# A change to a kernel

A Trainium2 kernel in raw Bass. Each change is traced through the code before it is run; then its result is given, and at the end why.

## The inputs

From the reference program:

~~~python
D_MODEL = 2048
BATCH = 1
SEQ = 1024
DEPTH = 1
DEC_BATCH = 8
DEC_SEQ = 8
PAST_LEN = 1024
PAGE_SIZE = 128
HEAD_DIM = 128
DIL_PAIRS = ((128, 1), (512, 4), (2048, 16))
N_GROUPS_A = len(DIL_PAIRS)
HEADS_PER_GROUP_A = 4
N_QH_A = N_GROUPS_A * HEADS_PER_GROUP_A
N_KVH_A = HEADS_PER_GROUP_A
WIDTH_A = HEADS_PER_GROUP_A * HEAD_DIM
WINDOW_MAX = 2048
N_QH_B = 8
N_KVH_B = 2
WIDTH_B = N_QH_B * HEAD_DIM
N_IDX_HEADS = 4
IDX_DIM = 64
TOPK_MAX = 256
BLOCK = 128
ROPE_THETA = 10000.0
EPS = 1e-6
SPLIT_SIZES = (N_QH_A * HEAD_DIM, N_KVH_A * HEAD_DIM, N_KVH_A * HEAD_DIM, WIDTH_A,
               N_QH_B * HEAD_DIM, N_KVH_B * HEAD_DIM, N_KVH_B * HEAD_DIM, WIDTH_B,
               N_IDX_HEADS * IDX_DIM, IDX_DIM, N_IDX_HEADS, D_MODEL, D_MODEL)
D_IN = sum(SPLIT_SIZES)
kernel_name = 'hybrid_dilated_dsa_gated_decode_step'
_drawn_inputs = setup_inputs
def setup_inputs(seed: int = 0) -> dict:
    key = jax.random.key(seed)
    ks = jax.random.split(key, 20)
    n_pages = PAST_LEN // PAGE_SIZE
    n_pool = (5 * DEC_BATCH * n_pages + 3) // 4
    win_buf = min(WINDOW_MAX, PAST_LEN)
    def nrm(k, shape, s=1.0):
        return s * jax.random.normal(k, shape, jnp.float32)
    page_table = jax.random.permutation(ks[7], n_pool)[: DEC_BATCH * n_pages].reshape(DEC_BATCH, n_pages).astype(jnp.int32)
    return {
        'x_prompt': nrm(ks[0], (BATCH, SEQ, D_MODEL)),
        'x_sample': nrm(ks[1], (DEC_BATCH, DEC_SEQ, D_MODEL)),
        'cache_win_k': nrm(ks[2], (DEPTH, DEC_BATCH, win_buf, N_KVH_A, HEAD_DIM)),
        'cache_win_v': nrm(ks[3], (DEPTH, DEC_BATCH, win_buf, N_KVH_A, HEAD_DIM)),
        'cache_k': nrm(ks[4], (DEPTH, n_pool, PAGE_SIZE, N_KVH_B, HEAD_DIM)),
        'cache_v': nrm(ks[5], (DEPTH, n_pool, PAGE_SIZE, N_KVH_B, HEAD_DIM)),
        'cache_idx_k': nrm(ks[6], (DEPTH, n_pool, PAGE_SIZE, IDX_DIM)),
        'page_table': page_table,
        'c_prompt': nrm(ks[8], (BATCH, D_MODEL)),
        'c_sample': nrm(ks[9], (DEC_BATCH, D_MODEL)),
        'g_norm': 1.0 + nrm(ks[10], (DEPTH, D_MODEL), 0.02),
        'w_ada': nrm(ks[11], (DEPTH, D_MODEL, 3 * D_MODEL), D_MODEL ** -0.5),
        'b_ada': nrm(ks[12], (DEPTH, 3 * D_MODEL), 0.02),
        'w_in': nrm(ks[13], (DEPTH, D_MODEL, D_IN), D_MODEL ** -0.5),
        'w_pa': nrm(ks[14], (DEPTH, WIDTH_A, D_MODEL), WIDTH_A ** -0.5),
        'w_pb': nrm(ks[15], (DEPTH, WIDTH_B, D_MODEL), WIDTH_B ** -0.5),
        'w_out': nrm(ks[16], (DEPTH, D_MODEL, D_MODEL), D_MODEL ** -0.5),
        'g_final': 1.0 + nrm(ks[17], (D_MODEL,), 0.02),
    }
def setup_inputs(seed=0):
    import zlib
    import numpy as np
    out = dict(_drawn_inputs(seed))
    spreads = {}
    factors = {'g_norm': 3.166, 'g_final': 2.826}
    for name, (base, spread) in spreads.items():
        noise = np.random.default_rng([zlib.crc32(name.encode()), seed]).standard_normal(out[name].shape)
        drawn = base * np.exp(spread * noise) if base else spread * noise
        out[name] = __import__('jax').numpy.asarray(drawn.astype(out[name].dtype))
    for name, factor in factors.items():
        out[name] = (out[name] * factor).astype(out[name].dtype)
    return out
~~~

## The kernel

This version passes the check below. Parts that the changes do not touch are left out, as marked.

~~~python
from contextlib import ExitStack
import numpy as np
import concourse.bass as bass
from concourse import mybir
F32 = mybir.dt.float32
F32R = mybir.dt.float32r
BF16 = mybir.dt.bfloat16
I32 = mybir.dt.int32
ALU = mybir.AluOpType
ACT = mybir.ActivationFunctionType
AX = mybir.AxisListType.X
P = 128
D = 2048
KT = D // P
SEQ = 1024
# ... lines 16 to 19 left out
TT = QT + 1
# ... lines 21 to 24 left out
HA, HB, KVB, GRP = 4, 8, 2, 3
# ... lines 26 to 52 left out
        half = dim // 2
# ... lines 54 to 98 left out
def need(eng, sem, value):
    if not (isinstance(value, int) and value <= 0):
        eng.wait_ge(sem, value)
def decode_step(nc, ins, outs, scr):
    ctx = ExitStack()
    with ctx:
# ... lines 105 to 107 left out
        def sem(name):
            return ctx.enter_context(nc.semaphore(name))
        banks = ctx.enter_context(nc.psum_tensor("banks", [P, 8, 512], F32))
# ... lines 111 to 224 left out
        def split_hi(act, t, par, width=P):
# ... lines 226 to 231 left out
            nc.scalar.copy(w_hi[:, par, :, 0:width], raw[:, :, 0:width]).then_inc(w_hi_set, 1)
# ... lines 233 to 311 left out
        def leave_rotated(dve, t, par, earlier, rotated, half, rows=P, plain=0, between=None):
# ... lines 313 to 346 left out
        ROT_ALL = 3 * N_IDX + sum(6 * run[1] for run in RUNS if run[2] == "rot")
# ... lines 348 to 367 left out
        p_t = at("p_t", [P, 2, SEQ], F32, A0 + 112128)
# ... lines 369 to 376 left out
        k_hi = at("k_hi", [P, KVB, SEQ], F32R, A0 + 165888)
        k_lo = at("k_lo", [P, KVB, TOK], F32R, A0 + HA * TOK * 4)
        q_hi = at("q_hi", [P, 2, 2, P], F32R, A0 + 205824)
        q_lo = [at(f"q_lo{i}", [P, HB, P], F32R, A0 + off + HA * P * 4) for i, off in enumerate((53760, 76288))]
        k_tok = at("k_tok", [P, TT, VW], F32, A0 + 135936)
        ki_tok = at("ki_tok", [P, TT, ID], F32, A0 + 163584)
        mask_f = at("mask_f", [P, 4 * P], F32, A0 + 182272)
        CW4 = SEQ // 2
        q_class = [[at(f"q_class{i}{j}", [P, 2, 2, CW4], F32, A0 + off) for j, off in enumerate(offs)]
                   for i, offs in enumerate(((53760, 174080), (76288, 84480)))]
        v_class = [at(f"v_class{i}", [P, CLS, HA * HD], F32, A0 + off) for i, off in enumerate((165888, 184320))]
        NM12, L12, UW = HA * HD, HA * HD + HA, HA * HD + 2 * HA
        c_row = [at(f"c_row{i}", [P, UW], F32, A0 + off) for i, off in enumerate((107008, 109088, 66048))]
        c_tok = [at(f"c_tok{i}", [P, UW], F32, A0 + off) for i, off in
                 enumerate((201088, 203168, 192512, 194592, 201088, 203168, 96768, 98848))]
        k_class = [at(f"k_class{i}", [P, CLS, 2 * P], F32, A0 + off) for i, off in
                   enumerate((61952, 102912, 130304, 192512))]
        by_class = lambda ap: ap.rearrange("p (u c) -> p c u", c=CLS)
        KV_PARTS = ((0, 2 * P), (2 * P, 5 * P), (5 * P, TOK))
        kv_landed = [sem(f"kv_landed{i}") for i in range(len(KV_PARTS))]
        h_freed = sem("h_freed")
        k_hi_set = sem("k_hi_set")
        k_lo_set = sem("k_lo_set")
        q_hi_set = sem("q_hi_set")
        q_lo_set = sem("q_lo_set")
        kv_turned = sem("kv_turned")
        kv_act = sem("kv_act")
        kv_dve = sem("kv_dve")
        kv_stored = sem("kv_stored")
        mask_cast = sem("mask_cast")
        q_landed = [sem(f"q_landed{i}") for i in range(2)]
        keep_landed = sem("keep_landed")
        keep_cast = sem("keep_cast")
        s_done = sem("s_done")
        mx_set = sem("mx_set")
        nmx_set = sem("nmx_set")
        exp_done = sem("exp_done")
# ... lines 414 to 422 stand in the diff
        o_out = sem("o_out")
        att_stored = [sem(f"att_stored{i}") for i in range(2)]
        class_q_landed, CLASS_Q0 = x_landed[0:2], 16 * TT // 3
        class_scored, CLASS_SCORED0 = score_done, 7 * IH
        class_nm_set, CLASS_NM0 = relu_set, 7 * IH
        class_exp, CLASS_EXP0 = acc_step, 7 * IH
        class_added, CLASS_ADDED0 = acc_set, 7
        class_turned, CLASS_TURNED0 = x_turned_bank, 4 * TT
        class_t_out, CLASS_T_OUT0 = x_copied, 4 * TT
        class_pv, CLASS_PV0 = x_scaled, TT
        class_u_out, CLASS_U_OUT0 = x_rstd, TT
        class_v_turned, CLASS_V0 = x_root, TT
        class_v_dve, CLASS_V_DVE0 = x_ssum, TT
        class_v_act, CLASS_V_ACT0 = gmod_set, KT // 2
        class_stored, CLASS_STORED0 = ada_landed, (96, 80, 80)
        c_landed, C_LANDED0 = (x_landed[2], w_aside_landed), (16 * TT // 3, 16)
        class_keys, CLASS_KEYS0 = lo_set, KT
        part_exp, PART_EXP0 = h_set, KT
        part_summed, PART_SUMMED0 = hs_mul, KT
        part_set, PART_SET0 = hi_set, KT
        JOBS = []
        for i in range(QT):
            for a in range(HA):
                JOBS += [("A", i, a), ("B", i, 2 * a), ("B", i, 2 * a + 1)]
        NJ = len(JOBS)
        PER = HA + HB
        blocks_of = lambda n: min(2, JOBS[n][1] + 1) if JOBS[n][0] == "A" else JOBS[n][1] + 1
        width_of = lambda n: blocks_of(n) * P
        CLASS_JOBS = [(half, c, a) for half in range(2) for c in range(CLS) for a in range(HA)]
# ... lines 452 to 478 stand in the diff
        aside = lambda x: 3 * x + LAG + 4 < PER * SMALL
        ot_bank = lambda x: 5 if aside(x) else O_BANK
        pv_bank = lambda n: 2 if n % 2 and n + LAG + 3 < PER * SMALL else O_BANK
        LAST_TWO = max(n for n in range(NJ) if pv_bank(n) == 2)
        LAST_ASIDE = max(x for x in range(NJ // 3) if aside(x))
        LATE = 6
        RING = (1, 5, 2, 7, 6)
        def turned_bank(t, kind):
            return RING[(4 * (t - LATE) + kind) % 5] if t >= LATE else 4 * (t % 2) + kind
        def flat(bank, rows, width):
            return banks[0:rows, bank:bank + (width + 511) // 512, :].rearrange("p b n -> p (b n)")[:, 0:width]
        def columns_stored(eng):
            eng.wait_ge(col_stored[0], 16 * ((N_PROJ - N_IDX) // 2))
            eng.wait_ge(col_stored[1], 16 * ((N_PROJ - N_IDX) // 2))
        def store_keys_values(sp, part):
            sp.wait_ge(kv_act, 2 * TT)
            sp.wait_ge(kv_dve, 3 * TT)
            for src, cols, big, small in ((k_tok, (0, 512), "win_k_prompt", "win_k_sample"),
                                          (v_tok, (0, 512), "win_v_prompt", "win_v_sample"),
                                          (k_tok, (512, 768), "k_prompt", "k_sample"),
                                          (v_tok, (512, 768), "v_prompt", "v_sample"),
                                          (ki_tok, (0, ID), "idx_k_prompt", "idx_k_sample"))[part]:
                a, b = cols
                sp.dma_start(flat_rows(outs[big]).rearrange("(t p) n -> p t n", p=P), src[:, 0:QT, a:b])\
                    .then_inc(kv_stored, 16)
                sp.dma_start(flat_rows(outs[small]), src[0:SMP, QT, a:b]).then_inc(kv_stored, 16)
        K_PART = lambda x: slice(x * 2 * P, (x + 1) * 2 * P)
        SPLIT = 2
        K_HI_STEPS = {13: 1, 16: 2, 19: 3, 22: 0}
        K_LO_STEPS = {13: 1, 16: 2, 19: 3, 24: 0}
        def q_pair(x):
            i, a = x // HA, x % HA
            return i, slice(2 * a, 2 * a + 2), q_tile[i % 2][:, HA + 2 * a:HA + 2 * a + 2, :]
        def sp_attention(sp):
            proj = scr["proj"]
            rows = scr["merged"].rearrange("k p n -> (k p) n")
            def load_class(half):
                for part in range(2):
                    for g in range(2):
                        first = T_QA + (g + 1) * HA + 2 * part
                        sp.dma_start(q_class[half][part][:, g],
                                     proj[first:first + 2, :, half * CW4:(half + 1) * CW4].rearrange("m p n -> p m n"))\
# ... lines 521 to 554 left out
            for x in range(2 * CLS):
                store_class(x)
                if x == CLS:
                    sp.wait_ge(class_scored, CLASS_SCORED0 + NC // 2)
# ... lines 559 to 563 left out
            def store_outputs(i):
                sp.wait_ge(ot_out, HA * (i + 1))
# ... lines 566 to 569 left out
            for i in range(QT):
                need(sp, s_done, PER * (i - 1))
                if i == 1:
                    sp.wait_ge(kv_turned, TT)
                    sp.wait_ge(class_scored, CLASS_SCORED0 + NC)
# ... lines 575 to 584 left out
                if 2 <= i < QT - 2:
                    sp.wait_ge(o_out, PER * (i - 1 if i < SMALL else SMALL))
# ... lines 587 to 594 left out
            sp.wait_ge(s_done, PER * (QT - 1))
# ... lines 596 to 599 left out
        def act_attention(act):
            nc.scalar.activation(ssum[:, 15:16], epst[:], ACT.Exp)
            def turned_a(t):
                rows = ROWS_OF(t)
                act.wait_ge(kv_turned, t + 1)
                nc.scalar.copy(k_tok[0:rows, t, 0:HA * HD], banks[0:rows, turned_bank(t, 0), :]).then_inc(kv_act, 1)
                nc.scalar.copy(v_tok[0:rows, t, 0:HA * HD], banks[0:rows, turned_bank(t, 1), :]).then_inc(kv_act, 1)
            for t in range(LATE):
                turned_a(t)
            def queries_hi(x):
# ... lines 610 to 612 left out
                nc.scalar.copy(q_hi[:, x % 2], raw).then_inc(q_hi_set, 1)
            def class_weights_out(m):
# ... lines 615 to 617 left out
                    act.wait_ge(class_pv, CLASS_PV0 + m - 1)
                nc.scalar.copy(p_t[:, m % 2, 0:n], banks[:, C_TURN(m), 0:n]).then_inc(class_t_out, 1)
            for y in range(NC):
                half, c, a = CLASS_JOBS[y]
                x, w = y // HA, 2 * (half + 1) * P
                if y >= C_LAG:
                    class_weights_out(y - C_LAG)
                if y == 2:
                    columns_stored(act)
                    act.wait_ge(mask_stored, 16 * len(PICKS))
                act.wait_ge(class_nm_set, CLASS_NM0 + y + 1)
                if y >= 3:
                    act.wait_ge(class_turned, CLASS_TURNED0 + y - 2)
                if x >= 3 and a == 0:
                    act.wait_ge(class_stored[x % 3], CLASS_STORED0[x % 3] + 16 * (x // 3))
                nc.scalar.activation(p_small[y % 3][:, 0:w], banks[:, C_BANK[y % 3], 0:w], ACT.Exp,
                                     bias=c_row[x % 3][:, NM12 + a:NM12 + a + 1], scale=-1.0,
                                     accum_out=c_row[x % 3][:, L12 + a:L12 + a + 1]).then_inc(class_exp, 1)
                if y < TT - LATE:
                    turned_a(LATE + y)
                if y in V_STEPS:
                    z = 2 * (y - C_LAG) + 1
                    act.wait_ge(class_v_turned, CLASS_V0 + z + 1)
                    nc.scalar.copy(v_class[z // CLS][:, z % CLS, :], banks[:, V_BANK[z % 2], :]).then_inc(class_v_act, 1)
            for n in range(NJ + LAG):
                m = n - LAG
                if n < C_LAG:
                    class_weights_out(NC - C_LAG + n)
                if n % 3 == 0 and SPLIT * HA <= n // 3 + 1 < NJ // 3:
                    queries_hi(n // 3 + 1)
                if n in K_HI_STEPS:
                    part = K_PART(K_HI_STEPS[n])
                    act.wait_ge(class_pv, CLASS_PV0 + NC)
                    nc.scalar.copy(k_hi[:, :, part], k_t[:, HA:, part]).then_inc(k_hi_set, 1)
                if 0 <= m < NJ and blocks_of(m) <= 4:
                    act.wait_ge(t_done, use_no["w", m, 0] + 1)
                    if m < 2:
# ... lines 655 to 665 stand in the diff
                    if n < 2:
                        act.wait_ge(class_turned, CLASS_TURNED0 + NC - 1 + n)
                    need(act, t_done, 0 if n < 3 else last_use(n - 3) + 1)
                    nc.scalar.activation(p_of(n)[:, 0:width_of(n)], flat(s_bank(n), P, width_of(n)), ACT.Exp,
                                         bias=nmx[:, n:n + 1], scale=-1.0 if in_place(n) else SCALE,
                                         accum_out=lsum[:, n:n + 1]).then_inc(exp_done, 1)
                    if kind == "A":
                        nc.scalar.activation(mx[:, n:n + 1], c_tok[i][:, NM12 + h:NM12 + h + 1], ACT.Exp,
                                             bias=nmx[:, n:n + 1], scale=-1.0).then_inc(part_exp, 1)
            act_sample(act)
        def last_use(n):
            return use_no["w", n, 1] if blocks_of(n) > 4 else use_no["w", n, 0]
        def flat_rows(ap):
            return ap.rearrange("l b t n -> (l b t) n" if len(ap.shape) == 4 else "l b t h d -> (l b t) (h d)")
        def pool_attention(pool):
            def cast_keep(i):
                pool.wait_ge(keep_landed, 16 * (i - 1))
                need(pool, nmx_set, PER * (i - 1))
                nc.gpsimd.tensor_copy(keep_b[:, i % 2, 0:(i + 1) * P], keep_f[:, 0:(i + 1) * P]).then_inc(keep_cast, 1)
            pool.wait_ge(small_in, 96)
            pool.wait_ge(kv_turned, 1)
            nc.gpsimd.tensor_copy(mask_b[:], mask_f[:]).then_inc(mask_cast, 1)
            def queries_lo(x):
                i, heads, raw = q_pair(x)
                pool.wait_ge(q_hi_set, x - SPLIT * HA + 1)
                nc.gpsimd.tensor_tensor(q_lo[i % 2][:, heads, :], raw, q_hi[:, x % 2], ALU.subtract).then_inc(q_lo_set, 1)
            def keys_in_class(a, half):
                part = slice(half * P, (half + 1) * P)
                for x in range(2 + half):
                    pool.wait_ge(kv_landed[x], 5 * 16)
                if a == HA - 1:
                    columns_stored(pool)
                nc.gpsimd.tensor_copy(k_class[a][:, :, part], by_class(k_t[:, a, 0:SEQ])[:, :, part])\
                    .then_inc(class_keys, 1)
            for a in range(HA):
                keys_in_class(a, 0)
            for y in range(NC):
# ... lines 703 to 708 left out
            def part_sum(n):
                _, i, a = JOBS[n]
# ... lines 711 to 722 left out
            for n in range(NJ):
                kind, i, _ = JOBS[n]
                if n % 3 == 0 and n:
                    part_scaled(n // 3 - 1)
                if n in K_LO_STEPS:
                    part = K_PART(K_LO_STEPS[n])
                    pool.wait_ge(k_hi_set, list(K_LO_STEPS).index(n) + 1)
                    if K_LO_STEPS[n] == 0:
                        pool.wait_ge(s_done, PER * SPLIT)
                    nc.gpsimd.tensor_tensor(k_lo[:, :, part], k_t[:, HA:, part], k_hi[:, :, part], ALU.subtract)\
                        .then_inc(k_lo_set, 1)
                if n % 3 == 0 and SPLIT * HA <= n // 3 + 1 < NJ // 3:
# ... lines 735 to 737 left out
                if n % PER == 4 and 2 <= i + 1 < QT:
                    cast_keep(i + 1)
                if i == 5 and n % PER in (3, 6, 9):
                    pool.wait_ge(o_out, PER * SMALL)
                    cast_sample_mask(pool, n % PER // 3 - 1)
            part_scaled(NJ // 3 - 1)
            pool_sample(pool)
        def dve_attention(dve):
# ... lines 746 to 753 left out
            def turned_out(x):
# ... lines 755 to 757 left out
                dve.wait_ge(ot_done, x + 1)
                nc.vector.tensor_copy(o_t[i % 2][:, a, :], banks[:, ot_bank(x), P:2 * P])
                nc.vector.tensor_copy(o_t[i % 2][:, HA + 2 * a:HA + 2 * a + 2, :],
                                      banks[:, ot_bank(x), 2 * P:4 * P].rearrange("p (m n) -> p m n", m=2)).then_inc(ot_out, 1)
            dve.wait_ge(mask_cast, 1)
            def class_out(m):
                x, a = m // HA, m % HA
                dve.wait_ge(class_pv, CLASS_PV0 + m + 1)
                nc.vector.tensor_copy(c_row[x % 3][:, a * HD:(a + 1) * HD], banks[:, C_OUT[m % 2], 0:HD])\
                    .then_inc(class_u_out, 1)
            for y in range(NC):
                half, c, a = CLASS_JOBS[y]
                x, blocks = y // HA, half + 1
                dve.wait_ge(class_scored, CLASS_SCORED0 + y + 1)
                if x >= 3 and a == 0:
                    dve.wait_ge(class_stored[x % 3], CLASS_STORED0[x % 3] + 16 * (x // 3))
                src = banks[:, C_BANK[y % 3], 0:2 * blocks * P].rearrange("p (g n) -> p g n", g=2)
                mask = mask_b[:].rearrange("p (g n) -> p g n", g=2)[:, :, (2 - blocks) * P:2 * P]
                nc.vector.tensor_tensor_reduce(out=src, in0=src, in1=mask, scale=-SCALE, scalar=-TAKEN, op0=ALU.add,
                                               op1=ALU.min, accum_out=c_row[x % 3][:, NM12 + a:NM12 + a + 1])\
                    .then_inc(class_nm_set, 1)
                if y < TT - LATE:
                    turned_b(LATE + y)
                if y in V_STEPS:
                    z = 2 * (y - C_LAG)
                    if z == CLS:
                        columns_stored(dve)
                    dve.wait_ge(class_v_turned, CLASS_V0 + z + 1)
                    nc.vector.tensor_copy(v_class[z // CLS][:, z % CLS, :], banks[:, V_BANK[z % 2], :])\
                        .then_inc(class_v_dve, 1)
                if y >= C_LAG + 1:
                    class_out(y - C_LAG - 1)
            for n in range(last_step):
                m = n - LAG
                if n == LAG + 1:
                    dve.wait_ge(class_stored[2], CLASS_STORED0[2] + 16 * 2)
                if 0 <= m < NJ and blocks_of(m) > 4:
                    dve.wait_ge(t_done, use_no["w", m, 0] + 1)
# ... lines 796 to 802 stand in the diff
                if n < NJ:
                    kind, i, h = JOBS[n]
                    dve.wait_ge(s_done, n + 1)
                    src = flat(s_bank(n), P, width_of(n))
                    if in_place(n):
                        if kind == "A":
                            dve.wait_ge(c_landed[i % 2], C_LANDED0[i % 2] + 16 * (i // 2 + 1))
                            mask = mask_b[:, 2 * P - width_of(n):2 * P]
                            least = c_tok[i][:, NM12 + h:NM12 + h + 1]
                        else:
                            dve.wait_ge(keep_cast, i - 1)
                            mask, least = keep_b[:, i % 2, 0:(i + 1) * P], -TAKEN
                        nc.vector.tensor_tensor_reduce(out=src, in0=src, in1=mask, scale=-SCALE, scalar=least,
                                                       op0=ALU.add, op1=ALU.min, accum_out=nmx[:, n:n + 1])\
                            .then_inc(nmx_set, 1)
                    else:
                        nc.vector.tensor_reduce(mx[:, n:n + 1], src, AX, ALU.max).then_inc(mx_set, 1)
                        dve.wait_ge(mx_set, sum(not in_place(k) for k in range(n + 1)))
                        nc.vector.tensor_scalar(nmx[:, n:n + 1], mx[:, n:n + 1], -SCALE, None, ALU.mult)\
                            .then_inc(nmx_set, 1)
                if 0 <= m < NJ and m % 3 == 0:
                    dve.wait_ge(exp_done, m + 3)
                    dve.wait_ge(part_summed, PART_SUMMED0 + 2 * (m // 3) + 2)
                    nc.vector.reciprocal(rinv[:, m:m + 3], lsum[:, m:m + 3]).then_inc(rinv_set, 1)
                if n <= C_LAG:
                    class_out(NC - C_LAG - 1 + n)
                m = n - LAG - 1
                if 0 <= m < NJ:
                    kind, i, h = JOBS[m]
                    dve.wait_ge(rinv_set, m // 3 + 1)
                    dve.wait_ge(pv_done, m + 1)
                    need(dve, ot_done, HA * (i - 1))
                    c0 = (h if kind == "A" else HA + h) * HD
                    if kind == "A":
                        dve.wait_ge(part_set, PART_SET0 + m // 3 + 1)
                        nc.vector.scalar_tensor_tensor(out=o_tok[i % 2][:, c0:c0 + HD], in0=banks[:, pv_bank(m), 0:HD],
                                                       scalar=rinv[:, m:m + 1], in1=c_tok[i][:, c0:c0 + HD],
                                                       op0=ALU.mult, op1=ALU.add).then_inc(o_out, 1)
# ... lines 841 to 843 left out
                if x is not None and aside(x):
                    turned_out(x)
            dve_sample(dve)
        def pe_attention(pe):
# ... lines 848 to 875 left out
                    if y >= 0:
                        s, was = LATE + y // 4, y % 4
                        if was < 2:
                            pe.wait_ge(kv_act, 2 * s + was + 1)
                        else:
                            pe.wait_ge(kv_dve, 3 * s + was)
                    turn(t, kind)
            def pieces(start, width):
                a = start
                while a < start + width:
                    b = min(start + width, (a // 512 + 1) * 512)
                    yield a, b
                    a = b
            def turn_class(z):
                if z >= 2 and z % 2 == 0:
                    pe.wait_ge(class_v_dve, CLASS_V_DVE0 + z // 2)
                if z >= 2 and z % 2:
                    pe.wait_ge(class_v_act, CLASS_V_ACT0 + z // 2)
                cols = slice(z // CLS * P, (z // CLS + 1) * P)
                for h in range(HA):
                    tr = nc.tensor.transpose(banks[:, V_BANK[z % 2], h * P:(h + 1) * P],
                                             by_class(v_t[:, h, 0:SEQ])[:, z % CLS, cols], ident[:])
                tr.then_inc(class_v_turned, 1)
            def class_scores(y):
                half, c, a = CLASS_JOBS[y]
                w = (half + 1) * P
                if y % (NC // 2) == 0:
                    pe.wait_ge(class_q_landed[half], CLASS_Q0 + 4 * 16)
                if c == 0:
                    pe.wait_ge(class_keys, CLASS_KEYS0 + half * HA + a + 1)
                if y >= 3:
                    pe.wait_ge(class_exp, CLASS_EXP0 + y - 2)
                for g in range(2):
                    mm = nc.tensor.matmul(banks[:, C_BANK[y % 3], g * w:(g + 1) * w],
                                          by_class(q_class[half][a // 2][:, g, a % 2, :])[:, c, :],
                                          k_class[a][:, c, 0:w], start=True, stop=True)
                mm.then_inc(class_scored, 1)
# ... lines 913 to 919 stand in the diff
            def class_values(m):
                half, c, a = CLASS_JOBS[m]
                pe.wait_ge(class_t_out, CLASS_T_OUT0 + m + 1)
                if c % 2 == 0:
                    pe.wait_ge(class_v_dve, CLASS_V_DVE0 + half * CLS // 2 + c // 2 + 1)
                else:
                    pe.wait_ge(class_v_act, CLASS_V_ACT0 + half * CLS // 2 + c // 2 + 1)
                if m >= 2:
                    pe.wait_ge(class_u_out, CLASS_U_OUT0 + m - 1)
                for b in range(half + 1):
                    mm = nc.tensor.matmul(banks[:, C_OUT[m % 2], 0:HD], p_t[:, m % 2, b * P:(b + 1) * P],
                                          v_class[b][:, c, a * HD:(a + 1) * HD], start=(b == 0), stop=(b == half))
                mm.then_inc(class_pv, 1)
            def scores(n, outputs):
                kind, i, h = JOBS[n]
                if n % PER == 0:
                    pe.wait_ge(q_landed[i % 2], 32 * (i // 2 + 1))
                if n < 2:
                    pe.wait_ge(class_exp, CLASS_EXP0 + NC - 1 + n)
# ... lines 939 to 946 stand in the diff
                        pe.wait_ge(k_lo_set, len(K_LO_STEPS))
                    if u == 0:
                        pe.wait_ge(q_lo_set, x - SPLIT * HA + 1)
                    for a, b in pieces(0, width):
                        dst = banks[:, s_bank(n) + a // 512, 0:b - a]
                        nc.tensor.matmul(dst, q_hi[:, x % 2, u, :], k_hi[:, kv, a:b], start=True, stop=False)
                        nc.tensor.matmul(dst, q_hi[:, x % 2, u, :], k_lo[:, kv, a:b], start=False, stop=False)
                        mm = nc.tensor.matmul(dst, q_lo[i % 2][:, h, :], k_hi[:, kv, a:b], start=False, stop=True)
                        if outputs is not None:
                            turn_outputs(outputs)
                            outputs = None
                    mm.then_inc(s_done, 1)
                    return
                if kind == "A":
                    strips = [(q_tile[i % 2][:, h, :], h, (i + 1) * P - width_of(n), width_of(n))]
                else:
                    strips = [(q_tile[i % 2][:, HA + h, :], HA + h // (HB // KVB), 0, (i + 1) * P)]
                at_col = 0
                for lhs, kh, key0, width in strips:
                    for a, b in pieces(at_col, width):
                        dst = banks[:, s_bank(n) + a // 512, a % 512:a % 512 + b - a]
                        mm = nc.tensor.matmul(dst, lhs, k_t[:, kh, key0 + a - at_col:key0 + b - at_col], start=True,
                                              stop=in_place(n))
                        if outputs is not None:
                            turn_outputs(outputs)
                            outputs = None
                        if in_place(n):
                            continue
                        mm = nc.tensor.matmul(dst[:, width - P:width], identb[:], mask_b[:, P:2 * P], start=False,
                                              stop=True)
                    at_col += width
                mm.then_inc(s_done, 1)
            def turn_weights(n, half):
                x = use_no["w", n, half]
# ... lines 981 to 1001 stand in the diff
                if n >= 3 and not aside(n // 3 - 1):
                    pe.wait_ge(ot_out, n // 3)
                c0 = h * HD if kind == "A" else (HA + h // (HB // KVB)) * HD
                first = i + 1 - blocks_of(n)
                for b in range(blocks_of(n)):
                    mm = nc.tensor.matmul(banks[:, pv_bank(n), 0:HD], p_t[:, n % 2, b * P:(b + 1) * P],
                                          v_tok[:, first + b, c0:c0 + HD], start=(b == 0), stop=(b == blocks_of(n) - 1))
                mm.then_inc(pv_done, 1)
            def turn_outputs(x):
                i, a = x // HA, x % HA
                pe.wait_ge(o_out, 3 * x + 3)
                if aside(x):
                    need(pe, ot_out, x)
                for y, m in enumerate((a, HA + 2 * a, HA + 2 * a + 1)):
                    tr = nc.tensor.transpose(banks[:, ot_bank(x), (y + 1) * P:(y + 2) * P],
                                             o_tok[i % 2][:, m * P:(m + 1) * P], ident[:])
                tr.then_inc(ot_done, 1)
            for y in range(NC):
                if y == C_LAG:
                    pe.wait_ge(kv_act, 2 * TT)
                    pe.wait_ge(kv_dve, 3 * TT)
                if y >= C_LAG:
                    class_turn_weights(y - C_LAG)
                class_scores(y)
                if y == 0:
                    pe.wait_ge(kv_act, 2 * LATE)
                    pe.wait_ge(kv_dve, 3 * LATE)
                if y < TT - LATE:
                    turn_late(LATE + y)
                if y in V_STEPS:
                    turn_class(2 * (y - C_LAG))
                    turn_class(2 * (y - C_LAG) + 1)
                if y >= C_LAG + 1:
                    class_values(y - C_LAG - 1)
            for n in range(last_step):
                m = n - LAG
                if n < C_LAG:
                    class_turn_weights(NC - C_LAG + n)
                if 0 <= m < NJ:
                    turn_weights(m, 0)
                x = triple_due(n)
                later = x is not None and aside(x)
                if n < NJ:
                    scores(n, None if later else x)
                elif x is not None:
                    turn_outputs(x)
                if n <= C_LAG:
                    class_values(NC - C_LAG - 1 + n)
                if ("w", m, 1) in use_no:
                    turn_weights(m, 1)
                if 0 <= m - 1 < NJ:
# ... lines 1053 to 1190 left out
        def pool_sample(pool):
            pool.wait_ge(pv_done, NJ)
# ... lines 1193 to 1217 left out
        def act_sample(act):
            def keys_out(s, groups):
                for j in groups:
                    act.wait_ge(st_done, s * KU + (j + 1))
                    nc.scalar.copy(kp_t[:, j * 512:(j + 1) * 512], banks[:, KEY_BANK[j], :]).then_inc(kp_act, 1)
            keys_out(0, BY_ACT)
            def body(b, par, half, last):
# ... lines 1225 to 1237 left out
                nc.scalar.copy(pb_t[:, 0:PAGES, :], banks[:, 7, :].rearrange("p (c r) -> p c r", c=PAGES))
                nc.scalar.copy(pb_t[0:SMP, PAGES, :], banks[0:SMP, 4, 0:SMP]).then_inc(pb_out, 1)
# ... lines 1240 to 1285 left out
                if not isinstance(b, int) or b >= 1:
                    outputs_out(dve, b - 1, 2)
                dve.wait_ge(sb_done, b + 1)
                link(nc.vector.tensor_reduce(col1(MXB, 0, SMP), flat(3, SMP, NK), AX, ALU.max), sb_step, 1, 1)
                nc.vector.tensor_scalar(col1(NMB, 0, SMP), col1(MXB, 0, SMP), -SCALE, None, ALU.mult)\
                    .then_inc(nmb_set, 1)
                if not last:
                    keys_out(b + 1, BY_DVE[3:])
                dve.wait_ge(eb_done, b + 1)
                nc.vector.reciprocal(col1(RB, 0, SMP), col1(LB, 0, SMP)).then_inc(rb_set, 1)
                dve.wait_ge(pa_turned, b + 1)
                nc.vector.tensor_copy(pa_t[:, 0:TA, :], banks[:, 6, 0:TA * 32].rearrange("p (c r) -> p c r", c=TA))
                nc.vector.tensor_copy(pa_t[0:SMP, TA, :], banks[0:SMP, 6, TA * 32:(TA + 1) * 32]).then_inc(pa_out, 1)
                dve.wait_ge(la_sum, b + 1)
                nc.vector.reciprocal(col1(RA, 0, P), banks[:, 2, 256:257]).then_inc(ra_set, 1)
                if last:
                    lower_o(dve, 0, 0)
                else:
                    rows_out(dve, b)
            each_sequence(dve, body)
            dve_merge(dve)
        def pe_sample(pe):
            def turn_keys(s, par, groups):
                for j in groups:
                    if j == 4:
                        pe.wait_ge(kp_act, s * KC + 1)
                    if j == 5:
                        pe.wait_ge(kp_act, s * KC + 2)
                    if j == 6:
                        pe.wait_ge(kp_act, s * KC + 3)
                    if j == 7:
                        pe.wait_ge(kp_dve, s * KC + 3)
                    for q in range(4):
                        x = 4 * j + q
                        if x < HA * TA:
                            src = win_k[par][:, x % TA, x // TA * HD:(x // TA + 1) * HD]
                        else:
                            y = x - HA * TA
# ... lines 1324 to 1331 stand in the diff
            def turn_outputs(bank):
                nc.tensor.transpose(banks[:, bank, 0:P], oa_row[:], ident[:])
                nc.tensor.transpose(banks[:, bank, P:P + SMP], ob_row[:], ident[0:SMP, 0:SMP]).then_inc(so_turned, 1)
            def strips():
                return (0, 512, 0), (512, 1024, 1), (1024, NK, 2)
            def body(b, par, half, last):
                pe.wait_ge(prep_set, 6 * b + 6)
                first = isinstance(b, int) and b == 0
                pe.wait_ge(kp_act, b * KC + KC)
                pe.wait_ge(kp_dve, b * KC + KC)
                for a, z, bank in ((0, 512, 0), (512, NKA, 1), (NKA, NKA + SMP, 1)):
                    c0 = a - 512 * bank
                    if c0 == 0 and bank == 1 and not first:
                        pe.wait_ge(o_row_set, b * 2 - 1)
                    for h in range(HA):
                        keys = kp_t[:, h * NKA + a:h * NKA + z] if a < NKA else k_s[:, h, :]
                        nc.tensor.matmul(banks[32 * h:32 * h + 32, bank, c0:c0 + z - a], qa_own[:, par, h, :], keys,
                                         start=(c0 == 0), stop=False, skip_group_check=True)
                for a, z, bank in ((0, 512, 0), (512, NKA, 1), (NKA, NKA + SMP, 1)):
                    c0 = a - 512 * bank
                    mask = mask_sb[:, a:z] if a < NKA else maskn[:, par, :]
                    mm = nc.tensor.matmul(banks[:, bank, c0:c0 + z - a], identb[:], mask, start=False, stop=True,
                                          skip_group_check=True)
                mm.then_inc(sa_done, 1)
                if not first:
                    pe.wait_ge(o_row_set, b * 2)
                    turn_outputs(2)
                if not last:
                    pe.wait_ge(k_landed[1 - par], (half + (1 + par)) * RAW)
                    turn_keys(b + 1, 1 - par, range(0, KA_U))
                for a, z, bank in strips():
                    if bank and not last:
                        pe.wait_ge(kp_dve, b * KC + (KC + bank))
                    for kv in range(KVB):
                        keys = (kp_t[:, KB0 + kv * PAST + a:KB0 + kv * PAST + z] if a < PAST
                                else k_s[:, HA + kv, :])
                        nc.tensor.matmul(banks[32 * kv:32 * kv + 32, 3 + bank, 0:z - a],
# ... lines 1369 to 1505 left out
        def higher_o(act, ch, g):
            act.wait_ge(og_set, 3 * ch + g + 1)
            ks, n = slice(4 * g, 4 * g + 4), WN[ch]
            nc.scalar.copy(o_hi[:, ks, 0:n], o_raw[:, ks, 0:n]).then_inc(o_hi_set, 1)
# ... lines 1510 to 1609 left out
        def act_merge(act):
            def split(s, u, q, ks):
# ... lines 1612 to 1615 left out
                nc.scalar.copy(u_hi[u % 2][:, 0:ks, :], u_raw[:, u, 0:ks, :]).then_inc(u_hi_set, 1)
            def upper(ch, c):
                act.wait_ge(m_set, c + (KT * ch + 1))
                nc.scalar.copy(m_hi[:, bass.ds(c, 1), 0:WN[ch]], m_raw[:, bass.ds(c, 1), 0:WN[ch]]).then_inc(m_hi_set, 1)
# ... lines 1620 to 1631 left out
            for ch in range(NCH):
                def merge_step(c, u, q):
# ... lines 1634 to 1639 left out
                    if isinstance(c, int) and ch == 0 and c in (2, 3):
                        act.wait_ge(gate_turned, c - 1)
                        nc.scalar.copy(gate_nat[:, (c - 2) * 2 * GW:(c - 1) * 2 * GW],
# ... lines 1643 to 1858 left out
        def pe_merge(pe, turn_outputs):
            def three_passes(dst, par, ks, n, hi, lo, before=None, whole=None):
                for k in ks:
                    if before:
                        before(k)
# ... lines 1864 to 1941 left out
        def own_queries(act):
            act.wait_ge(idx_zeroed, 1)
            act.wait_ge(rot_set, 6)
            for h in range(IH):
                src = qi_t[ID * (h % 2):ID * (h % 2) + ID, h // 2, SEQ:TOK].rearrange(
                    "p (j b t) -> p j b t", b=2, t=NT)
                for b in range(2):
                    last = nc.scalar.copy(qi_own[ID * b:ID * b + ID, h, :, b * NT:(b + 1) * NT], src[:, :, b, :])
# ... lines 1950 to 2095 left out
        def _(act):
# ... lines 2097 to 2105 left out
            def turned_rows(s):
                for q in range(2):
                    act.wait_ge(x_turned_bank, 4 * s + (q + 1))
                    nc.scalar.copy(xn_t[:, 4 * q:4 * q + 4, X_COLS(s)],
                                   banks[:, X_BANK[q], :].rearrange("p (k r) -> p k r", k=4)[:, :, 0:X_ROWS(s)])\
                        .then_inc(x_copied, 1)
            def modulation_rows(n):
                act.wait_ge(ada_used, n + 1)
                need(act, ada_folded, n)
                nc.scalar.copy(mod_r[:], banks[:, 3, 0:ADA_C]).then_inc(mod_r_set, 1)
            def high_rows(ks):
                for k in ks:
                    act.wait_ge(h_set, k + 1)
                    nc.scalar.copy(h_hi[:, k, :], xn_t[:, k, :]).then_inc(hi_set, 1)
# ... lines 2120 to 2143 left out
            for n in range(NB // 2 * PAGES // 4):
                act.wait_ge(idx_turned, n + 1)
                nc.scalar.copy(past_t[n // 4][:, n // 2 % 2, n % 2 * 512:(n % 2 + 1) * 512], banks[:, 6 + n % 2, :])\
# ... lines 2147 to 2158 left out
            def gate_rows(g):
                act.wait_ge(ada_used, g + (ADA_N + 1))
                act.wait_ge(ada_folded, g + ADA_N)
                nc.scalar.copy(gate_r[:], banks[:, 6, 0:P]).then_inc(mod_r_set, 1)
# ... lines 2163 to 2178 left out
        def _(dve):
# ... lines 2180 to 2262 left out
            for first, pairs, how, pick in RUNS:
# ... lines 2264 to 2273 left out
                with dve.Fori(0, pairs - last) as i:
                    for u in range(2):
# ... lines 2276 to 2280 left out
                        elif pick:
# ... lines 2282 to 2473 left out
~~~

## The check

Each version is built for the chip and then run in the instruction-level simulator with its race detector on. The run must end, and the outputs must be finite and agree with the reference within bounds. A version can fail by a data race, a semaphore race, a deadlock, NaN or inf, wrong values, a read of memory that it has not written, or a refusal by the build. The simulator fills memory that was never written with NaN and refuses most reads of bytes that still belong to an earlier tile. The race detector takes semaphore waits and drains, with what follows from them, as order. Queue order serves between TensorE's matmuls and transposes, except in the row-tile case below; on another engine it does not order a compute instruction's write after an earlier compute instruction's read, whatever the distance. It also counts as data races, when nothing orders them, two engines on one PSUM bank and 32-partition quadrant, reads included; two matmuls from different row tiles of one tiling mode into one bank and quadrant; and two Pool instructions in which different Q7 cores both read or both write the same 16 partitions, the cores being counted from each operand's start partition. A wait on an engine's compute instruction covers its earlier compute instructions. Most reads of SBUF or PSUM bytes last written under another tensor's name are refused, padding included.

## Change 1, to the kernel above

~~~diff
--- before.py
+++ after.py
@@ -414,9 +414,8 @@
         groups_added = sem("groups_added")
         rinv_set = sem("rinv_set")
         t_done = sem("t_done")
-        t_out = sem("t_out")
-        end_act = sem("end_act")
-        end_dve = sem("end_dve")
+        t_act = sem("t_act")
+        t_dve = sem("t_dve")
         ot_done = sem("ot_done")
         ot_out = sem("ot_out")
         pv_done = sem("pv_done")
@@ -452,27 +451,27 @@
         NC = len(CLASS_JOBS)
         C_LAG = 3
         C_BANK = (0, 3, 4)
-        C_TURN = lambda m: 5 if m % 2 and m >= NC // 2 else T_BANK
+        C_TURN = lambda m: 5 if m % 2 and m >= NC // 4 else T_BANK
         C_OUT = (7, 2)
         V_STEPS = range(C_LAG, C_LAG + CLS)
         V_BANK = (1, 5)
         KEY_STEPS = (7, 9, 11, 13)
         SMALL = 4
         p_of = lambda n: (p_small if JOBS[n][1] < SMALL else p_big)[n % 3]
-        s_bank = lambda n: (0, 3, 4)[n % 3] if JOBS[n][1] < SMALL else ((0, 5)[n // 3 % 2], 1, 3)[n % 3]
+        s_bank = lambda n: ((0, 3, 4) if JOBS[n][1] < SMALL else (0, 1, 3))[n % 3]
         in_place = lambda n: JOBS[n][0] == "A" or JOBS[n][1] >= 2
         s_banks = lambda n: set(range(s_bank(n), s_bank(n) + (width_of(n) + 511) // 512))
         exps_before = lambda n: max([m + 1 for m in range(n) if s_banks(m) & s_banks(n)], default=0)
         T_BANK, O_BANK = 6, 7
-        END = NJ - 2
-        END_BANKS = (6, 0, 5)
-        t_bank = lambda m, half: T_BANK if m < END else END_BANKS[(2 * (m - END) + half) % 3]
         USES = []
         for m in range(NJ):
             USES.append(("w", m, 0))
             if blocks_of(m) > 4:
                 USES.append(("w", m, 1))
         use_no = {u: x for x, u in enumerate(USES)}
+        by_dve = lambda u: u[2] == 0 and blocks_of(u[1]) > 4
+        copied_before = lambda x, dve: sum(by_dve(u) == dve for u in USES[:x])
+        t_bank = lambda m, half: (T_BANK, 1 if JOBS[m][1] < SMALL else 5)[use_no["w", m, half] % 2]
         LAG = 3
         triple_due = lambda n: (n - LAG - 2) // 3 if n >= LAG + 2 and (n - LAG - 2) % 3 == 2 else None
         last_step = NJ + LAG + 2
@@ -655,11 +654,11 @@
                         act.wait_ge(class_pv, CLASS_PV0 + NC - 1 + m)
                     need(act, pv_done, m - 1)
                     w = blocks_of(m) * P
-                    nc.scalar.copy(p_t[:, m % 2, 0:w], banks[:, T_BANK, 0:w]).then_inc(t_out, 1)
+                    nc.scalar.copy(p_t[:, m % 2, 0:w], banks[:, t_bank(m, 0), 0:w]).then_inc(t_act, 1)
                 if ("w", m, 1) in use_no:
                     act.wait_ge(t_done, use_no["w", m, 1] + 1)
                     nc.scalar.copy(p_t[:, m % 2, 512:blocks_of(m) * P], banks[:, t_bank(m, 1), 0:(blocks_of(m) - 4) * P])\
-                        .then_inc(t_out if m < END else end_act, 1)
+                        .then_inc(t_act, 1)
                 if n < NJ:
                     kind, i, h = JOBS[n]
                     act.wait_ge(nmx_set, n + 1)
@@ -796,7 +795,7 @@
                     need(dve, pv_done, m - 1)
                     w = 4 * P
                     nc.vector.tensor_copy(p_t[:, m % 2, 0:w], banks[:, t_bank(m, 0), 0:w])\
-                        .then_inc(t_out if m < END else end_dve, 1)
+                        .then_inc(t_dve, 1)
                 x = triple_due(n)
                 if x is not None and not aside(x):
                     turned_out(x)
@@ -913,7 +912,7 @@
             def class_turn_weights(m):
                 pe.wait_ge(class_added, CLASS_ADDED0 + m + 1)
                 if m:
-                    pe.wait_ge(class_t_out, CLASS_T_OUT0 + (m if m <= NC // 2 else m - 1))
+                    pe.wait_ge(class_t_out, CLASS_T_OUT0 + (m if m <= NC // 4 else m - 1))
                 for b in range(CLASS_JOBS[m][0] + 1):
                     tr = nc.tensor.transpose(banks[:, C_TURN(m), b * P:(b + 1) * P], p_small[m % 3][:, b * P:(b + 1) * P], ident[:])
                 tr.then_inc(class_turned, 1)
@@ -939,8 +938,8 @@
                 need(pe, exp_done, exps_before(n))
                 if i == SMALL and 2 in s_banks(n):
                     pe.wait_ge(o_out, LAST_TWO + 1)
-                if i == SMALL and 5 in s_banks(n):
-                    pe.wait_ge(ot_out, LAST_ASIDE + 1)
+                if i == SMALL and 1 in s_banks(n):
+                    pe.wait_ge(t_act, copied_before(use_no["w", PER * SMALL - 1, 0] + 1, False))
                 if kind == "B" and i >= SPLIT:
                     x, u, kv, width = n // 3, n % 3 - 1, h // (HB // KVB), (i + 1) * P
                     if n == PER * SPLIT + 1:
@@ -981,21 +980,21 @@
                 pe.wait_ge(exp_done, n + 1)
                 if n == 0:
                     pe.wait_ge(class_t_out, CLASS_T_OUT0 + NC)
-                if n < END or (n, half) == (END, 0):
-                    need(pe, t_out, x)
-                if (n, half) == (END + 1, 1):
-                    pe.wait_ge(end_dve, 1)
+                before = [y for y in range(x) if t_bank(*USES[y][1:]) == t_bank(n, half)]
+                if before and by_dve(USES[before[-1]]):
+                    pe.wait_ge(t_dve, copied_before(before[-1] + 1, True))
+                elif before:
+                    pe.wait_ge(t_act, copied_before(before[-1] + 1, False))
+                if t_bank(n, half) == 5:
+                    pe.wait_ge(ot_out, LAST_ASIDE + 1)
                 for b in range(4 * half, min(4 * half + 4, blocks_of(n))):
                     tr = nc.tensor.transpose(banks[:, t_bank(n, half), b % 4 * P:(b % 4 + 1) * P],
                                              p_of(n)[:, b * P:(b + 1) * P], ident[:])
                 tr.then_inc(t_done, 1)
             def values(n):
                 kind, i, h = JOBS[n]
-                if n < END:
-                    pe.wait_ge(t_out, last_use(n) + 1)
-                else:
-                    pe.wait_ge(end_dve, n - END + 1)
-                    pe.wait_ge(end_act, n - END + 1)
+                need(pe, t_dve, copied_before(last_use(n) + 1, True))
+                pe.wait_ge(t_act, copied_before(last_use(n) + 1, False))
                 if n < 2:
                     pe.wait_ge(class_u_out, CLASS_U_OUT0 + NC)
                 need(pe, o_out, n if n > LAST_TWO else n - 1)
@@ -1324,8 +1323,8 @@
                             src = pool_k[par][:, y % PAGES, y // PAGES * HD:(y // PAGES + 1) * HD]
                         tr = nc.tensor.transpose(banks[:, KEY_BANK[j], q * P:(q + 1) * P], src, ident[:])
                     tr.then_inc(st_done, 1)
-            pe.wait_ge(end_dve, 2)
-            pe.wait_ge(end_act, 2)
+            pe.wait_ge(t_dve, copied_before(len(USES), True))
+            pe.wait_ge(t_act, copied_before(len(USES), False))
             pe.wait_ge(ot_out, NJ // 3)
             pe.wait_ge(k_landed[0], RAW)
             turn_keys(0, 0, range(KU))
~~~

### Trace

1. The diff, hunk by hunk.
 - Semaphores: `t_out`, `end_act`, `end_dve` go; `t_act`, `t_dve` come.
 - `C_TURN`: odd class jobs use bank 5 from NC//4 instead of NC//2. `s_bank` for large jobs becomes (0, 1, 3), without the 0/5 alternation. `END`, `END_BANKS` go. `t_bank` becomes bank 6 for even uses, and bank 1 (small jobs) or 5 (large) for odd uses. `by_dve` and `copied_before` are new.
 - ACT: weight copies read `t_bank(m, 0)` and increment `t_act`, both halves.
 - DVE: first-half copies of large B jobs increment `t_dve`.
 - PE `class_turn_weights`: the `class_t_out` threshold switches at NC//4.
 - PE `scores`: at i == SMALL the wait for bank 5 becomes a wait on `t_act` for bank 1.
 - PE `turn_weights` and `values`: waits rewritten over the two semaphores, with an `ot_out` wait for bank 5.
 - PE `pe_sample`: the final waits are rewritten.

2. Numbers. SEQ 1024 over P 128 gives QT = 8 and TT = 9. With HA = 4, each i yields 12 jobs, so PER = 12 and NJ = 96; small jobs are n = 0..47. `CLASS_JOBS` has 2·CLS·4 entries; CLS is in lines left out, but `by_class(...)[:, z % CLS, cols]` takes 128-wide columns with z // CLS up to 1, so 256 keys per class and CLS = 4. NC = 32, NC//4 = 8. `blocks_of` exceeds 4 only for B jobs with i ≥ 4. Hence `USES` holds x = m for m = 0..47, then five per triple: 48 + 16·5 = 128 uses.

3. Class turns in bank 5 start at m = 9, at PE step y = 12. Do they meet a pending read of bank 5? `V_BANK[1]` is 5, its last transpose is z = 7 at y = 6, and ACT copies it at y = 6. PE's `class_scores(11)` waits for `class_exp` at 9, from ACT's exp y = 8, behind that copy on ACT; a wait on an engine's compute instruction covers its earlier compute instructions. The late turns in bank 5 are covered by `pe.wait_ge(kv_dve, 3 * TT)` and the `kv_act` wait at y = 3.
 The thresholds: m = 8 (bank 6) waits for 8 copies, so copy 7 is done. m = 9 (bank 5) waits for 8. m = 10 (bank 6) waits for 9, so copy 8 is done. m = 31 waits for 30, covering copy 29. This part holds.

4. Small weight turns. x = 0 goes to bank 6 behind `class_t_out` at NC. x = 1 goes to bank 1 with `before` empty. Who last read bank 1? DVE's copy of z = 6, the fourth `class_v_dve`; `class_values` with half 1, c = 2 waits for 2 + 1 + 1 = 4. x = 2 waits for `t_act` ≥ 1, x = 3 for ≥ 2, x = 47 for ≥ 46. Scores in this range sit in 0, 3, 4, values in 2 or 7, aside outputs in 5. Bank 1 is disjoint from all of them.

5. Counting. ACT copies m in order, half 0 if `blocks_of(m) <= 4`, then half 1. This is the `USES` order without the DVE ones, so `copied_before(.., False)` counts `t_act` exactly. `t_dve` is raised only by DVE. For `values(0)` the DVE count is the integer 0, which `need` skips, and `t_act` must reach 1. Each semaphore has a single incrementing engine, so no count can be met by a different increment.

6. The new wait in `scores`: `if i == SMALL and 1 in s_banks(n): pe.wait_ge(t_act, copied_before(use_no["w", PER * SMALL - 1, 0] + 1, False))`. `PER * SMALL - 1` is 47, its use number is 47, and `copied_before(48, False)` is 48, because no small use is by DVE. Which n meets it first? n = 48 is A: bank 0, width 256, set {0}. n = 49 is B with i = 4: `s_bank` = (0, 1, 3)[1] = 1, width 640, set {1, 2}. The wait is therefore issued in `scores(49)`, and it needs 48 copies.

7. Can 48 copies exist at that time? PE's main loop at n = 49 has m = 46 and runs `turn_weights(46, 0)`, then `scores(49, ...)`. Use 47 is turned by `turn_weights(47, 0)`, at n = 50, behind `scores(49)` in PE's own stream. ACT copies use 47 at its step n = 50, after `act.wait_ge(t_done, use_no["w", 47, 0] + 1)`, that is `t_done` ≥ 48. When PE stands in `scores(49)`, `t_done` is at most 47 (uses 0..46), so `t_act` is at most 47.

8. Is there another source of the forty-eighth increment? `t_act` appears in ACT's half-0 copy and half-1 copy only. The half-1 copy needs m ≥ 49, later still on ACT. `t_done` is incremented only in `turn_weights`. PE waits for ACT's copy of use 47; ACT waits for PE's transpose of use 47; that transpose is behind the waiting PE instruction. The cycle is closed and depends on no timing.

9. Does the neighbouring wait suffer the same way? `LAST_TWO` is the largest odd n with n + 6 < 48, which is 41; `o_out` ≥ 42 comes from DVE step 45, with PE work issued by then. That wait keeps distance by its lag, whereas the bank 1 rule has none: use 47 is odd, so bank 1 is in use up to step 50 while the scores claim it at step 49.

10. Remaining places. The bank 5 wait, `ot_out` ≥ 14: aside holds for 3x + 7 < 48, so `LAST_ASIDE` = 13, whose transpose is at step 46, before the first bank 5 weight turn at step 52. `s_bank` large reuse is ordered by `exps_before`, which recomputes from the new banks. The final waits equal the totals: 32 by DVE and 96 by ACT. Operands remain PSUM transposes and PSUM-to-SBUF copies by ACT and DVE, legal as before; no space changes.

11. Weighing. No race was found in the parts that run before job 49, and the semaphore counts are exact. The wait in `scores(49)` asks for a copy whose transpose PE issues one step later, on every schedule. The forecast is that PE, ACT and then the other engines stop for ever around step 49.

Verdict before the run: it deadlocks (chance of passing: 2 in 100).

### Result

The version deadlocked.

~~~text
DeadlockException: Deadlock detected!
simulate(): machine quiescent with 9 timeline(s) still parked — deadlock:
  Core 0: ACT waits for DVE, DVE waits for PE, PE waits for ACT.
  The program has branches, so an instruction said to be still to come may never run.
  Core 0: ACT is stuck at I-5672 (EventSemaphore, just before kernel.py:668): nmx_set (Sem175) is 49 and must be >= 50. DVE I-19381 (ISA, kernel.py:814) would add 1, but comes 4 instructions after I-8507, where DVE is stuck; 46 more instructions would add to it.
  Core 0: DVE is stuck at I-8507 (TensorCopy, kernel.py:758): ot_done (Sem182) is 14 and must be >= 15. PE I-13740 (Matmult, kernel.py:1015) would add 1, but comes 6 instructions after I-13733, where PE is stuck; 17 more instructions would add to it.
  Core 0: PE is stuck at I-13733 (EventSemaphore, just before kernel.py:951): t_act (Sem180) is 47 and must be >= 48. ACT I-5676 (TensorCopy, kernel.py:657) would add 1, but comes 3 instructions after I-5672, where ACT is stuck; 48 more instructions would add to it.
  Core 0: SP is stuck at I-605 (EventSemaphore, just before kernel.py:530): o_out (Sem185) is 45 and must be >= 48. DVE I-8516 (TensorScalarPtr, kernel.py:837) would add 1, but comes 7 instructions after I-8507, where DVE is stuck; 50 more instructions would add to it.
  Core 0: PL is stuck at I-3260 (TensorScalarPtr, kernel.
~~~

## Trying a fix

Step 7 found this fault: PE's stop with `t_act` at 47, needing 48, is the wait in `scores(49)`; ACT's `nmx_set` at 49 and DVE's `ot_done` at 14 follow. Use 47 must leave bank 1; bank 5 is free from step 46, so the wait counts to use 45.

~~~diff
--- before.py
+++ after.py
@@ -472,5 +472,5 @@
         by_dve = lambda u: u[2] == 0 and blocks_of(u[1]) > 4
         copied_before = lambda x, dve: sum(by_dve(u) == dve for u in USES[:x])
-        t_bank = lambda m, half: (T_BANK, 1 if JOBS[m][1] < SMALL else 5)[use_no["w", m, half] % 2]
+        t_bank = lambda m, half: (T_BANK, 1 if m < PER * SMALL - 1 else 5)[use_no["w", m, half] % 2]
         LAG = 3
         triple_due = lambda n: (n - LAG - 2) // 3 if n >= LAG + 2 and (n - LAG - 2) % 3 == 2 else None
@@ -940,5 +940,5 @@
                     pe.wait_ge(o_out, LAST_TWO + 1)
                 if i == SMALL and 1 in s_banks(n):
-                    pe.wait_ge(t_act, copied_before(use_no["w", PER * SMALL - 1, 0] + 1, False))
+                    pe.wait_ge(t_act, copied_before(use_no["w", PER * SMALL - 3, 0] + 1, False))
                 if kind == "B" and i >= SPLIT:
                     x, u, kv, width = n // 3, n % 3 - 1, h // (HB // KVB), (i + 1) * P
~~~

Bank 1's last weight turn becomes use 45, issued at step 48, so the 46 copies needed by `scores(49)` can arrive. Use 47 enters bank 5 at step 50 behind `ot_out` at 14; use 49 finds it through `before` and waits for 48 copies. No space changes. The remaining risk is a fault after job 49, especially at the hand-over to the sample part, whose bank uses are partly unprinted. Chance of passing: 85 in 100.

The patched version passed the check.

The run confirms the cure: the check passes with use 47 in bank 5 and a wait for 46 copies; the patched version was not run on a chip. No order is added beyond need. Only use 47 gives up bank 1; the rest of the change stays. The offsets 1 and 3 rest on uses 45 and 47 being odd. The `o_out` and `ot_out` bank hand-overs need no mending: their last increments come from steps 45 and 46.

## Why change 1 failed

The deciding rule comes from the code: a wait cannot precede, in one engine's stream, the work its increment depends on. Before the change, small weight turns stayed in bank 6, and the wait of the large scores for bank 5 asked for `ot_out` ≥ 14, whose last output is turned and copied at step 46. The Trainium skill's page "Debugging Trainium Hangs" counts unsatisfiable semaphore waits among the causes of hangs, so a chip would hang too (not run).

The trace in hindsight. The forecast was right. Steps 6 and 7 decided it, and they hold.

Step 8 says "ACT waits for PE's transpose of use 47"; that is true of the copy's dependency, but it is not where ACT stops. ACT never reaches that `t_done` wait, which is at its step 50; it is parked at step 49, behind DVE. The dependency through use 47 is still a true cycle.

CLS = 4 was inferred from the slices and bore on no deciding step.

To carry over. When a PSUM bank is handed from a lagged stage to an earlier one, compare the loop step at which the old stage's last use is issued with the step of the new wait; with a lag of 3, use 47 is turned at step 50, after the wait at step 49.
